# A change to a kernel

A Trainium2 kernel in raw Bass. Each change is traced through the code before it is run; then its result is given, and at the end why.

## The inputs

From the reference program:

~~~python
D_MODEL = 1024
BATCH = 1
SEQ = 256
DEPTH = 2
N_MIXERS = 2
N_ATTN_LAYERS = (DEPTH + 1) // 2
N_GDN_LAYERS = DEPTH // 2
D_FF = 2816
NORM_EPS = 1e-6
ATTN_Q_HEADS = 16
ATTN_KV_HEADS = 4
ATTN_HEAD_DIM = 64
ATTN_GROUP = ATTN_Q_HEADS // ATTN_KV_HEADS
WINDOW = 128
ATTN_BLOCK = 128
ROPE_DIM = ATTN_HEAD_DIM // 4
ROPE_THETA = 500000.0
ATTN_Q_W = ATTN_Q_HEADS * ATTN_HEAD_DIM
ATTN_KV_W = ATTN_KV_HEADS * ATTN_HEAD_DIM
ATTN_IN = ATTN_Q_W + 2 * ATTN_KV_W
GDN_HEADS = 8
GDN_DK = 128
GDN_DV = 128
GDN_CONV = 4
GDN_CHUNK = 64
GDN_QK_W = GDN_HEADS * GDN_DK
GDN_V_W = GDN_HEADS * GDN_DV
GDN_CONV_W = 2 * GDN_QK_W + GDN_V_W
GDN_IN = GDN_CONV_W + GDN_V_W + 2 * GDN_HEADS
kernel_name = "hybrid_swa_sink_gdn_macaron"
_drawn_inputs = setup_inputs
def setup_inputs(seed: int = 0) -> dict:
    key = jax.random.key(seed)
    ks = jax.random.split(key, 24)
    f32 = jnp.float32
    def nrm(k, shape, fan_in):
        return jax.random.normal(k, shape, f32) * (fan_in ** -0.5)
    def gain(k, shape):
        return 1.0 + 0.05 * jax.random.normal(k, shape, f32)
    x = jax.random.normal(ks[0], (BATCH, SEQ, D_MODEL), f32)
    positions = (jnp.arange(SEQ, dtype=jnp.int32)[None, :]
                 + jax.random.randint(ks[1], (BATCH, 1), 0, 4096, dtype=jnp.int32))
    dt = jnp.exp(jax.random.uniform(ks[17], (N_GDN_LAYERS, GDN_HEADS), f32, np.log(1e-3), np.log(1e-1)))
    return {
        "x": x,
        "positions": positions,
        "ffn1_norm": gain(ks[2], (DEPTH, D_MODEL)),
        "ffn1_w_gate_up": nrm(ks[3], (DEPTH, D_MODEL, 2 * D_FF), D_MODEL),
        "ffn1_w_down": nrm(ks[4], (DEPTH, D_FF, D_MODEL), D_FF),
        "mix_norm": gain(ks[5], (DEPTH, D_MODEL)),
        "ffn2_norm": gain(ks[6], (DEPTH, D_MODEL)),
        "ffn2_w_gate_up": nrm(ks[7], (DEPTH, D_MODEL, 2 * D_FF), D_MODEL),
        "ffn2_w_down": nrm(ks[8], (DEPTH, D_FF, D_MODEL), D_FF),
        "attn_w_in": nrm(ks[9], (N_ATTN_LAYERS, D_MODEL, ATTN_IN), D_MODEL),
        "attn_b_in": 0.02 * jax.random.normal(ks[10], (N_ATTN_LAYERS, ATTN_IN), f32),
        "attn_sinks": jax.random.normal(ks[11], (N_ATTN_LAYERS, ATTN_Q_HEADS), f32),
        "attn_w_out": nrm(ks[12], (N_ATTN_LAYERS, ATTN_Q_W, D_MODEL), ATTN_Q_W),
        "attn_b_out": 0.02 * jax.random.normal(ks[13], (N_ATTN_LAYERS, D_MODEL), f32),
        "gdn_w_in": nrm(ks[14], (N_GDN_LAYERS, D_MODEL, GDN_IN), D_MODEL),
        "gdn_conv_w": nrm(ks[15], (N_GDN_LAYERS, GDN_CONV, GDN_CONV_W), GDN_CONV),
        "gdn_A_log": jnp.log(jax.random.uniform(ks[16], (N_GDN_LAYERS, GDN_HEADS), f32, 1.0, 16.0)),
        "gdn_dt_bias": dt + jnp.log(-jnp.expm1(-dt)),
        "gdn_norm_w": gain(ks[18], (N_GDN_LAYERS, GDN_DV)),
        "gdn_w_out": nrm(ks[19], (N_GDN_LAYERS, GDN_V_W, D_MODEL), GDN_V_W),
        "final_norm": gain(ks[20], (D_MODEL,)),
    }
def setup_inputs(seed=0):
    import zlib
    import numpy as np
    out = dict(_drawn_inputs(seed))
    spreads = {}
    factors = {'gdn_norm_w': 2.681}
    for name, (base, spread) in spreads.items():
        noise = np.random.default_rng([zlib.crc32(name.encode()), seed]).standard_normal(out[name].shape)
        drawn = base * np.exp(spread * noise) if base else spread * noise
        out[name] = __import__('jax').numpy.asarray(drawn.astype(out[name].dtype))
    for name, factor in factors.items():
        out[name] = (out[name] * factor).astype(out[name].dtype)
    return out
~~~

## The kernel

This version passes the check below. Parts that the changes do not touch are left out, as marked.

~~~python
from contextlib import ExitStack
import numpy as np
import concourse.bass as bass
from concourse import mybir
ALU = mybir.AluOpType
ACT = mybir.ActivationFunctionType
F32 = mybir.dt.float32
F32R = mybir.dt.float32r
BF16 = mybir.dt.bfloat16
I32 = mybir.dt.int32
AX = mybir.AxisListType.X
P = 128
D = 1024
SEQ = 256
TT = SEQ // P
KT = D // P
# ... lines 17 to 20 left out
BANK = 512
# ... lines 22 to 24 left out
HQ, HKV, DH = 16, 4, 64
# ... lines 26 to 29 left out
GH, DK = 8, 128
HG = 4
# ... lines 32 to 36 left out
FFN_UNITS = GU_UNITS + DOWN_UNITS
ATT_IN_UNITS, OUT_UNITS = 6, D // (2 * P)
GDN_IN_UNITS = 4 * NG * 2
U_FFN = [0] * 4
# ... lines 41 to 45 left out
U_GDN = U_FFN[2] + FFN_UNITS
U_GDN_OUT = U_GDN + GDN_IN_UNITS
U_FFN[3] = U_GDN_OUT + OUT_UNITS
U_END = U_FFN[3] + FFN_UNITS
E_FFN, E_ATT, E_GDN = [0, 2, 3, 5], 1, 4
# ... lines 51 to 65 stand in the diff
HALF_PAIRS = PAIRS // 2
ITEMS = [(t, p) for c in range(2) for t in range(TT) for p in range(c * HALF_PAIRS, (c + 1) * HALF_PAIRS)]
# ... lines 68 to 87 left out
BIAS_STEP = 14
PIECE_STEP = {6: 0, 7: 4, 8: 8, 9: 12}
OUT_PARTS = {11: [(0, 1, 0, 0)], 12: [(0, 1, 0, 1)], 13: [(0, 1, 1, 0)], 14: [(0, 1, 1, 1)],
             15: [(1, 1, 0, 0)], 16: [(1, 1, 0, 1)], 17: [(1, 1, 1, 0), (0, 0, 0, 0), (0, 0, 0, 1)],
             18: [(1, 1, 1, 1), (0, 0, 1, 0), (0, 0, 1, 1)]}
CONV_BANKS = [(0, 1), (2, 3), (6, 7)]
KK_BANK, QK_BANK = [2, 3], [6, 7]
Y_BANK, Z_BANK, XT_BANK = [2, 3], [2, 3], [6, 7]
EARLY_Q, LATE_O = 2 * (len(LEVELS) - 1), 11
U_BANK, O_BANK, W_BANK, S_BANK, QS_BANK = [2, 6], [7, 3], 3, 6, 2
RHO, RK = 12, 13
# ... lines 99 to 106 left out
def build(nc, x, positions, ffn1_norm, ffn1_w_gate_up, ffn1_w_down, mix_norm, ffn2_norm,
# ... lines 108 to 111 left out
    with ctx:
        def sb(name, shape, dt=F32, where=ctx):
            return where.enter_context(nc.sbuf_tensor(name, shape, dt))
        def sem(name):
            return ctx.enter_context(nc.semaphore(name))
        sb("to_grid_0", [P, 96])
        x_sb = sb("x_sb", [P, TT, D])
        xT_hi = sb("xT_hi", [P, KT, SEQ], F32R)
        xT_lo = sb("xT_lo", [P, KT, SEQ], F32R)
        w_raw = [sb(f"w_raw{i}", [P, UNIT]) for i in range(RING)]
        w_hi = [sb(f"w_hi{i}", [P, UNIT], F32R) for i in range(RING)]
# ... lines 123 to 129 stand in the diff
        spare = sb("spare", [P, 1])
        mean_sq = sb("mean_sq", [P, TT])
        inv_ms = sb("inv_ms", [P, TT])
        rstd = sb("rstd", [P, TT])
# ... lines 134 to 172 left out
        with ExitStack() as gdn_mem:
            g_oT_hi = sb("g_oT_hi", [P, KT, SEQ], F32R, gdn_mem)
            g_oT_lo = sb("g_oT_lo", [P, KT, SEQ], F32R, gdn_mem)
            cT = [sb(f"{n}_T", [P, HG, SEQ], F32, gdn_mem) for n in "qkv"]
# ... lines 177 to 186 left out
            gates = sb("gates", [P, 10, TT, GH], F32, gdn_mem)
            sc = sb("sc", [P, 14, TT, HG], F32, gdn_mem)
            head_vec = sb("head_vec", [P, 3, GH], F32, gdn_mem)
# ... lines 190 to 203 left out
        bank = [ctx.enter_context(nc.psum_tensor(f"bank{i}", [P, BANK], F32)) for i in range(8)]
        ENTER_BANKS = [4, 2]
        FIRST_BANKS = [4, 0, 1, 3]
# ... lines 207 to 212 stand in the diff
        part_loaded = [[sem(f"part_loaded{u}_{j}") for j in range(4)] for u in range(FIRST)]
        first_hi = sem("first_hi")
# ... lines 215 to 219 left out
        unit_done = sem("unit_done")
# ... lines 221 to 223 left out
        ident_ready = sem("ident_ready")
        cols_psum = sem("cols_psum")
# ... lines 226 to 232 stand in the diff
        ssq_ready = sem("ssq_ready")
        inv_ready = sem("inv_ready")
        rstd_ready = sem("rstd_ready")
# ... lines 236 to 272 left out
        ba_psum = sem("ba_psum")
        ba_ready = sem("ba_ready")
# ... lines 275 to 280 stand in the diff
        z_silu = sem("z_silu")
        z_ready = sem("z_ready")
# ... lines 283 to 332 left out
        def wait_split(eng, u0, i=0):
            eng.wait_ge(split_ready, u0 + 1 + 4 * i)
# ... lines 335 to 358 left out
        def _(sp):
            def load(u0, i, src):
                if u0 >= RING or looped(i):
                    wait_split(sp, u0 - RING, i)
                for half in range(2):
                    dst, s = src(half)
# ... lines 365 to 445 left out
        def _(pool):
# ... lines 447 to 538 left out
            pool.wait_ge(rstd_ready, RSTD_FINAL + 1)
# ... lines 540 to 543 left out
        def _(act):
            def split_hi(u0, i=0):
                act.wait_ge(raw_loaded[u0 % RING], raw_wait(u0, i))
                if u0 >= RING:
                    act.wait_ge(unit_done, u0 - RING + 1 + 4 * i)
                act.activation(w_hi[u0 % RING][:], w_raw[u0 % RING][:], ACT.Copy).then_inc(hi_ready, 1)
            def parts_hi(u0):
                for j in range(4):
                    act.wait_ge(part_loaded[u0][j], 16)
                    at = slice(j * BANK, (j + 1) * BANK)
                    act.activation(w_hi[u0][:, at], w_raw[u0][:, at], ACT.Copy).then_inc(
                        part_hi if j < 3 else hi_ready, 1)
            def piece_hi_part(n, j):
                u0 = U_ATT + n
                act.wait_ge(raw_loaded[u0 % RING], raw_wait(u0, 0))
                act.wait_ge(unit_done, u0 - RING + 1)
                at = slice(j * BANK, (j + 1) * BANK)
                act.activation(w_hi[u0 % RING][:, at], w_raw[u0 % RING][:, at], ACT.Copy).then_inc(
                    piece_hi if j < 3 else hi_ready, 1)
            def square(e, t, src, junk):
                act.activation(junk, src, ACT.Square, accum_out=ssq[:, t:t + 1]).then_inc(ssq_ready, 1)
            def root(n, cols=slice(0, TT)):
                act.wait_ge(inv_ready, n)
                act.activation(rstd[:, cols], inv_ms[:, cols], ACT.Sqrt).then_inc(rstd_ready, 1)
            def enter_hi(e, ns=range(4)):
                for n in ns:
                    t, half = quarters(e)[n]
# ... lines 571 to 580 stand in the diff
                               ACT.Copy).then_inc(hT_hi_ready, 1)
            def gate_chunk(f, j, i, before):
                u, c = U_FFN[f] + 2 * j, NCH * f + j
                act.wait_ge(unit_done, u + 2 + 4 * i)
                for t in range(TT):
                    if c >= 2 or looped(i):
                        act.wait_ge(h_ready, 2 * (c - 2) + t + 1 + 4 * i)
                    act.activation(silu_g[j % 2][:, t, :], bank[gu_banks(j)[t]][:, 0:FC], ACT.Silu,
                                   scale=rstd[:, t:t + 1]).then_inc(silu_ready, 1)
# ... lines 590 to 594 left out
            def ffn(f):
# ... lines 596 to 606 left out
                if f == 3:
                    act.wait_ge(unit_done, U_FFN[3])
# ... lines 609 to 611 left out
                act.wait_ge(rstd_ready, RSTD_FFN[f])
# ... lines 613 to 641 left out
            for j in range(4):
                act.activation(xT_hi[:, j, 0:P], bank[FIRST_BANKS[j]][:, 0:P], ACT.Copy,
                               scale=norm_cols[:, norm_col(0, j):norm_col(0, j) + 1]).then_inc(
# ... lines 645 to 673 left out
            for s in range(STEPS + 3):
                for n, (c, t) in enumerate(OUTS):
                    if s == HI_STEP[n]:
                        act.wait_ge(oT_psum, n + 1)
                        act.activation(a_oT_hi[:, 4 * c:4 * c + 4, t * P:(t + 1) * P],
                                       bank[2 * c + t][:].rearrange("p (k n) -> p k n", k=4),
                                       ACT.Copy).then_inc(o_hi_ready, 1)
                if s < len(ITEMS):
# ... lines 682 to 687 left out
                    for h in range(2):
                        z = act.activation(pr[:, h, 0:keys], bank[6 + s % 2][:, h * keys:(h + 1) * keys], ACT.Exp,
                                           scale=DH ** -0.5, bias=sm_nmax[:, s, h:h + 1],
# ... lines 691 to 706 left out
                        piece_hi_part(n, s - first)
            for d in range(OUT_UNITS - 1):
# ... lines 709 to 720 stand in the diff
            act.dma_start(head_vec[:, 0, :], gdn_A_log[0:1, :].broadcast_to([P, GH])).then_inc(g_loaded, 16)
# ... lines 722 to 734 stand in the diff
                                           ACT.Copy, scale=conv_cols[:, col:col + 1])
                    z.then_inc(conv_first, 1)
                if part < 2:
                    split_hi(U_GDN + 2 * n + 4)
                    split_hi(U_GDN + 2 * n + 5)
                if meanwhile:
                    meanwhile()
                if part == 2:
                    split_hi(U_GDN + 2 * n + 4)
                act.wait_ge(conv_sum, HG * (3 * g + part + 1))
                act.activation(cT[part][:], cT[part][:], ACT.Silu).then_inc(conv_ready, 1)
# ... lines 746 to 752 left out
            def g_copy(g, f, dst):
                act.wait_ge(g_fill, FILLS_G * g + f + 1)
                act.activation(dst, bank[4 + f % 2][:].rearrange("p (h n) -> p h n", h=HG),
                               ACT.Copy).then_inc(g_evac_act, 1)
            def copy(ready, value, dst, b, signal):
                act.wait_ge(ready, value)
                act.activation(dst, bank[b][:].rearrange("p (h n) -> p h n", h=HG), ACT.Copy).then_inc(signal, 1)
            for g in range(NG):
                def b_and_a():
                    act.wait_ge(ba_psum, 1)
                    act.activation(ba_T[:], bank[6][:, 0:SEQ], ACT.Copy).then_inc(ba_ready, 1)
                def k_scaled():
                    act.wait_ge(k_scales, g + 1)
                    for h in range(HG):
                        z = act.activation(k_dec[:, h, :], bank[4][:, h * DK:(h + 1) * DK], ACT.Copy,
                                           scale=gates[:, 4, 0, HG * g + h:HG * g + h + 1])
                    z.then_inc(g_evac_k, 1)
                    for h in range(HG):
                        z = act.activation(k_w[:, h, :], bank[5][:, h * DK:(h + 1) * DK], ACT.Copy,
                                           scale=sc[:, 6, 1, h:h + 1])
                    z.then_inc(g_evac_k, 1)
                    for t in range(TT):
# ... lines 775 to 781 stand in the diff
                    act.wait_ge(gate_act, 3)
                    act.activation(gates[:, 9], gates[:, 8], ACT.Ln, bias=1.0).then_inc(gate_act, 1)
                    act.wait_ge(cum_psum, 1)
# ... lines 785 to 791 stand in the diff
                for t in range(TT):
                    squares(g, t, 0, g_evac_act)
                for t in range(TT):
                    act.wait_ge(decay_diff, TT * g + t + 1)
                    act.activation(Lm[t][:], Lm[t][:], ACT.Exp, scale=-1.0).then_inc(decay_exp, 1)
# ... lines 797 to 800 left out
                act.activation(sc[:, RHO:RK + 1], sc[:, 2:4], ACT.Sqrt).then_inc(kq_root, 1)
                conv(g, 2, k_scaled)
                split_hi(U_GDN + 8 * g + 9)
                for t in range(TT):
                    act.wait_ge(g_fill, FILLS_G * g + FILL_XO + t + 1)
                    act.activation(XT[t][:, 0:2, :], bank[4 + t][:, 0:2 * P].rearrange("p (h n) -> p h n", h=2),
                                   ACT.Copy).then_inc(g_evac_act, 1)
                act.wait_ge(unit_done, U_GDN + 8 * (g + 1))
                for t in range(TT):
# ... lines 810 to 816 stand in the diff
                for n in range(1, nl):
                    for t in range(TT):
                        act.wait_ge(XT_psum, TT * ((nl - 1) * g + n - 1) + t + 1)
                        act.activation(XT[t][:, 0:2, :], bank[XT_BANK[t]][:, 0:2 * P].rearrange("p (h n) -> p h n", h=2),
                                       ACT.Copy).then_inc(XT_copied, 1)
                    if n <= TT:
                        t = n - 1
                        act.wait_ge(g_fill, FILLS_G * g + FILL_V + t + 1)
                        for h in range(HG):
                            z = act.activation(v_beta[:, t, h, :], bank[4 + t][:, h * DK:(h + 1) * DK], ACT.Copy,
                                               scale=sc[:, 4, t, h:h + 1])
# ... lines 828 to 841 left out
                act.activation(sc[:, 7], sc[:, 11], ACT.Sqrt).then_inc(o_root, 1)
                split_hi(U_GDN + 8 * g + 10)
                for t in range(TT):
                    act.wait_ge(g_fill, FILLS_G * g + FILL_O + t + 1)
                    act.activation(g_oT_hi[:, HG * g:HG * (g + 1), t * P:(t + 1) * P],
                                   bank[4 + t][:].rearrange("p (h n) -> p h n", h=HG),
                                   ACT.Copy).then_inc(o_hi_ready, 1)
# ... lines 849 to 857 left out
            def final_scale(t, half):
# ... lines 859 to 861 left out
                act.activation(y_sb[:, t, at], y_sb[:, t, at], ACT.Copy,
                               scale=rstd[:, t:t + 1]).then_inc(y_ready[t][half], 1)
# ... lines 864 to 874 left out
        def _(dve):
# ... lines 876 to 880 left out
            def split_lo(u0, i=0):
                dve.wait_ge(hi_ready, u0 + 1 + 4 * i)
                dve.tensor_tensor(w_lo[u0 % RING][:], w_raw[u0 % RING][:], w_hi[u0 % RING][:].bitcast(F32),
                                  ALU.subtract).then_inc(split_ready, 1)
            def parts_lo(u0):
                for j in range(4):
                    at = slice(j * BANK, (j + 1) * BANK)
                    if j < 3:
                        dve.wait_ge(part_hi, 3 * (u0 - 1) + j + 1)
                    else:
                        dve.wait_ge(hi_ready, u0 + 1)
                    dve.tensor_tensor(w_lo[u0][:, at], w_raw[u0][:, at], w_hi[u0][:, at].bitcast(F32),
                                      ALU.subtract).then_inc(part_split if j < 3 else split_ready, 1)
# ... lines 894 to 904 left out
            def residual(e, n, factor):
                t, half = quarters(e)[n]
                acc = ATT_ACC if e == E_FFN[1] else ACC
                if n < 3:
                    dve.wait_ge(acc_done, 3 * (e - 1) + n + 1)
                else:
                    dve.wait_ge(unit_done, RESIDUAL_UNIT[e - 1])
# ... lines 912 to 927 stand in the diff
                dve.reciprocal(inv_ms[:, cols], mean_sq[:, cols]).then_inc(inv_ready, 1)
            def hT_lo_part(f, j, i):
                dve.wait_ge(hT_hi_ready, NCH * f + j + 1 + 2 * i)
                at = bass.ds((j + 2 * i) * BANK, BANK)
                dve.tensor_tensor(hT_lo[:, at], bank[4 + j % 2][:], hT_hi[:, at].bitcast(F32),
                                  ALU.subtract).then_inc(hT_lo_ready, 1)
            def gate_chunk(f, j, i, before):
                u, c = U_FFN[f] + 2 * j, NCH * f + j
                for t in range(TT):
# ... lines 937 to 939 left out
                    dve.scalar_tensor_tensor(h_row[j % 2][:, t, :], bank[gu_banks(j)[t]][:, FC:2 * FC],
                                             rstd[:, t:t + 1], silu_g[j % 2][:, t, :],
                                             ALU.mult, ALU.mult).then_inc(h_ready, 1)
                split_lo(u + 4, i)
                if before:
# ... lines 945 to 979 stand in the diff
                split_lo(u + RING - 1)
                dve.wait_ge(rstd_ready, RSTD_FFN[f])
# ... lines 982 to 1071 left out
            for s in range(STEPS + 4):
# ... lines 1073 to 1099 left out
                if BIAS_STEP <= s < BIAS_STEP + 4:
# ... lines 1101 to 1104 left out
                    dve.tensor_tensor(x_sb[:, t, at], x_sb[:, t, at], b_out[:, at], ALU.add).then_inc(bias_added, 1)
# ... lines 1106 to 1110 left out
                for n, (c, t) in enumerate(OUTS):
                    if s == LO_STEP[n]:
                        dve.wait_ge(o_hi_ready, n + 1)
                        dst = slice(t * P, (t + 1) * P)
                        dve.tensor_tensor(a_oT_lo[:, 4 * c:4 * c + 4, dst],
                                          bank[2 * c + t][:].rearrange("p (k n) -> p k n", k=4),
                                          a_oT_hi[:, 4 * c:4 * c + 4, dst].bitcast(F32),
                                          ALU.subtract).then_inc(o_lo_ready, 1)
            for d in range(OUT_UNITS - 2):
                split_lo(U_ATT_OUT + d + RING)
            dve.wait_ge(bias_added, 2 * TT)
# ... lines 1122 to 1132 stand in the diff
                    for h in range(HG):
                        if shift == 1 and h % 2 == 0:
                            dve.wait_ge(conv_first, 2 * (3 * g + part) + h // 2 + 1)
                        col = (CONV - 1 - shift) * 24 + part * 8 + HG * g + h
                        src = bank[CONV_BANKS[part][h // 2]]
                        z = dve.scalar_tensor_tensor(
                            cT[part][:, h, shift:SEQ], src[:, (h % 2) * SEQ:(h % 2 + 1) * SEQ - shift],
                            conv_cols[:, col:col + 1], cT[part][:, h, shift:SEQ], ALU.mult, ALU.add)
                        if shift == CONV - 1:
                            z.then_inc(conv_sum, 1)
                        elif h == HG - 1:
                            after(z)
                if part < 2 and split:
                    split_lo(U_GDN + 2 * n + 4)
                    if n:
                        split_lo(U_GDN + 2 * n + 5)
            def gate(ins):
                gsteps[0] += 1
                ins.then_inc(gate_dve, 1)
                return gsteps[0]
# ... lines 1153 to 1167 stand in the diff
                    dve.wait_ge(gate_dve, gate(dve.scalar_tensor_tensor(
                        gates[:, 6], gates[:, 5], 0.0, gates[:, 9], ALU.max, ALU.add)))
                    assert gate(dve.scalar_tensor_tensor(
                        gates[:, 1], gates[:, 6], -1.0, head_vec[:, 2, :].unsqueeze(1).broadcast_to([P, TT, GH]),
                        ALU.mult, ALU.mult)) == GATE_G
                    split_lo(U_GDN + 5)
# ... lines 1174 to 1181 stand in the diff
                    for h in range(HG):
                        z = dve.tensor_scalar(Lm[t][:, h, :], Lm[t][:, h, :],
                                              gates[:, 2, t, HG * g + h:HG * g + h + 1], 0.0,
                                              ALU.subtract, ALU.max)
# ... lines 1186 to 1191 stand in the diff
                after(dve.tensor_scalar(sc[:, 3], sc[:, 1], EPS, None, ALU.add))
                dve.reciprocal(sc[:, 2:4], sc[:, 2:4]).then_inc(kq_inv, 1)
                dve.wait_ge(kq_root, g + 1)
                after(dve.tensor_tensor(sc[:, 4], sc[:, RK], gates[:, 0, :, hs], ALU.mult))
# ... lines 1196 to 1205 left out
                for t in range(TT):
# ... lines 1207 to 1210 left out
                    dve.tensor_tensor(first_halves(t, 0), first_halves(t, 0),
                                      even_odd(ident[:].unsqueeze(1).broadcast_to([P, HG, P]), 0),
                                      ALU.add).then_inc(X_ready, 1)
# ... lines 1214 to 1260 left out
                for t in range(TT):
                    dve.wait_ge(o_hi_ready, 4 + TT * g + t + 1)
                    dst = slice(t * P, (t + 1) * P)
# ... lines 1264 to 1296 left out
            dve.wait_ge(rstd_ready, RSTD_FINAL + 2)
# ... lines 1298 to 1301 left out
        def _(pe):
            def products(out_ap, a, b, start, stop, **kw):
                pe.matmul(out_ap, a[0], b[0], start=start, stop=False, **kw)
                pe.matmul(out_ap, a[0], b[1], start=False, stop=False, **kw)
                return pe.matmul(out_ap, a[1], b[0], start=False, stop=stop, **kw)
            def xT(kt, t):
                at = slice(t * P, (t + 1) * P)
                return xT_hi[:, kt, at], xT_lo[:, kt, at]
            def ring(u0, at):
                return w_hi[u0 % RING][:, at], w_lo[u0 % RING][:, at]
            def enter(e, n):
# ... lines 1313 to 1333 stand in the diff
                if not by_parts:
                    wait_split(pe, u0, i)
                for t in range(TT):
                    if e is not None and (e or kh or t):
                        pe.wait_ge(xT_lo_ready, 4 * e + quarters(e).index((t, kh)) + 1)
# ... lines 1339 to 1350 left out
                    if t == TT - 1:
                        z.then_inc(unit_done, 1)
# ... lines 1353 to 1368 left out
            def out_unit(u0, d, n, operand, ready, e, acc=ACC):
                wait_split(pe, u0 + d)
                for m, (t, half) in enumerate(quarters(e)):
                    ready(2 * d, t)
                    for j in range(2):
                        kt = 2 * d + j
# ... lines 1375 to 1391 stand in the diff
            def ffn(f, e_next):
                gate_chunk(f, 0, 0)
                if f == 0:
                    pe.wait_ge(conv_loaded, 16)
                    pe.transpose(bank[5][:, 0:CONV_ROWS], conv_rows,
                                 ident[0:CONV_ROWS, 0:CONV_ROWS]).then_inc(cols_psum, 1)
# ... lines 1398 to 1403 left out
                for d in range(DOWN_UNITS):
                    out_unit(U_FFN[f] + GU_UNITS, d, DOWN_UNITS, hT,
                             lambda kt, t: pe.wait_ge(hT_lo_ready, NCH * f + kt // 2 + 1), e_next)
# ... lines 1407 to 1415 left out
            pe.transpose(bank[7][:, 0:NORM_ROWS], norm_rows, ident[0:NORM_ROWS, 0:NORM_ROWS]).then_inc(cols_psum, 1)
# ... lines 1417 to 1428 left out
            def q_part(ms):
                for m in ms:
                    kh, t, j = m // 8, m // 4 % 2, m % 4
# ... lines 1432 to 1522 left out
            for d in range(2, OUT_UNITS):
                out_unit(U_ATT_OUT, d, OUT_UNITS, att_o,
                         lambda kt, t: pe.wait_ge(o_lo_ready, 2 * (kt // HALF_PAIRS) + t + 1), E_FFN[1], ATT_ACC)
# ... lines 1526 to 1541 left out
            def channel_unit(u0, kh, banks, e=None, part=range(4 * HG)):
                wait_split(pe, u0)
                if e is not None:
                    pe.wait_ge(xT_lo_ready, 4 * e + quarters(e).index((TT - 1, kh)) + 1)
                for m in part:
                    h, j = m // 4, m % 4
                    kt = 4 * kh + j
                    z = products(bank[banks[h // 2]][:, (h % 2) * SEQ:(h % 2 + 1) * SEQ],
                                 ring(u0, slice(j * BANK + h * P, j * BANK + (h + 1) * P)),
                                 (xT_hi[:, kt, :], xT_lo[:, kt, :]),
                                 start=(kt == 0 and h % 2 == 0), stop=(kt == KT - 1),
# ... lines 1553 to 1558 stand in the diff
                    channel_unit(U_GDN + 8 * (g + 1), 0, CONV_BANKS[0], None, range(m, m + 1))
            def heads(b, a, m, ready=None):
                for h in range(HG):
                    z = pe.matmul(bank[b][:, h * P:(h + 1) * P], a(h), m(h), start=True, stop=True)
                return z
            def pairs(to, a, m):
# ... lines 1565 to 1573 left out
            q_T, k_T, v_T = cT
            nl = len(LEVELS)
            for g in range(NG):
# ... lines 1577 to 1584 stand in the diff
                    pe.wait_ge(O_ready, TT * g)
# ... lines 1586 to 1591 stand in the diff
                                     (xT_hi[:, kt, :], xT_lo[:, kt, :]), start=(kt == 0), stop=(kt == KT - 1))
                    z.then_inc(ba_psum, 1)
                channel_unit(u + 2, 0, CONV_BANKS[1])
                if g == 0:
                    pe.wait_ge(ba_ready, 1)
                    for t in range(TT):
                        z = pe.transpose(bank[7][:, tile[t]], ba_T[:, tile[t]], ident[:])
                    z.then_inc(dec_psum, 1)
                channel_unit(u + 3, 1, CONV_BANKS[1])
                if g == 0:
                    pe.wait_ge(gate_dve, GATE_G)
                    pe.wait_ge(g_masks, 1)
                    n = TT * GH
                    pe.matmul(bank[6][:, 0:n], upper[:], gates[:, 1].rearrange("p t h -> p (t h)"),
                              start=True, stop=True)
                    pe.matmul(bank[6][:, n:2 * n], ones[:], gates[:, 1].rearrange("p t h -> p (t h)"),
# ... lines 1608 to 1612 left out
                    g_transposes(g, t, lambda t, h: q_T[:, h, tile[t]])
                if g == 0:
                    pe.wait_ge(gate_dve, GATE_G + 2)
                    pe.wait_ge(cum_ready, 1)
                for kh in range(2):
                    channel_unit(u + 4 + kh, kh, CONV_BANKS[2])
                pe.wait_ge(conv_ready, 3 * g + 2)
                for t in range(TT):
                    g_transposes(g, FILL_K + t, lambda t, h: k_T[:, h, tile[t]])
                for t in range(TT):
                    heads(KK_BANK[t], lambda h: k_T[:, h, tile[t]],
# ... lines 1624 to 1717 left out
~~~

## The check

Each version is built for the chip and then run in the instruction-level simulator with its race detector on. The run must end, and the outputs must be finite and agree with the reference within bounds. A version can fail by a data race, a semaphore race, a deadlock, NaN or inf, wrong values, a read of memory that it has not written, or a refusal by the build. The simulator fills memory that was never written with NaN and refuses most reads of bytes that still belong to an earlier tile.

## Change 1, to the kernel above

~~~diff
--- before.py
+++ after.py
@@ -51,15 +51,15 @@
 GDN_COLS = [part * D + g * HG * DK for g in range(NG) for part in range(4)]
 ATT_COLS = [D, 0, BANK]
 A_LOADS, G_LOADS = 3, 4
-GATE_G = 7
+GATE_6, GATE_G, GATE_SUMS = 5, 9, 11
 NORM_ROWS, CONV_ROWS = 2 * 3 * KT, CONV * 3 * D // P
 def norm_col(e, kt):
     return (e % 3) * 2 * KT + (e // 3) * KT + kt
 def quarters(e):
-    if e in (E_GDN, 6):
+    if e == 6:
         return [(t, half) for t in range(TT) for half in range(2)]
     return [(t, half) for half in range(2) for t in range(TT)]
-RSTD_FFN, RSTD_ATT, RSTD_GDN, RSTD_FINAL = [1, 3, 4, 7], 2, 4, 7
+RSTD_FFN, RSTD_ATT, RSTD_GDN, RSTD_FINAL = [1, 3, 4, 6], 2, 5, 6
 RESIDUAL_UNIT = [U_ATT, U_FFN[1], U_FFN[2], U_GDN, U_FFN[3], U_END]
 PHASE_UNIT = [U_FFN[0], U_ATT, U_FFN[1], U_FFN[2], U_GDN, U_FFN[3]]
 ATT_BANKS = [(6, 7), (0, 1), (2, 3)]
@@ -123,7 +123,7 @@
         w_lo = [sb(f"w_lo{i}", [P, UNIT], F32R) for i in range(RING)]
         y_sb = sb("y_sb", [P, TT, D])
         ident = sb("ident", [P, P])
-        diag_rstd = sb("diag_rstd", [P, TT, P])
+        rstd_rows = sb("rstd_rows", [P, TT, P])
         norm_cols = sb("norm_cols", [P, NORM_ROWS])
         conv_cols = sb("conv_cols", [P, CONV_ROWS])
         ssq = sb("ssq", [P, TT])
@@ -207,6 +207,13 @@
         ACC = [(6, 7), (0, 1)]
         ATT_ACC = [(6, 0), (7, 1)]
         GATE_UP = [(6, 7), (0, 1), (2, 3)]
+        def enter_bank(e, n, j):
+            t, half = quarters(e)[n]
+            if e == E_GDN:
+                return bank[(4 + j // 2, 2 + j // 2, 5, 4)[n]][:, j * P:(j + 1) * P]
+            if e == 0 and n == 0:
+                return bank[FIRST_BANKS[j]][:, 0:P]
+            return bank[ENTER_BANKS[t] + half][:, j * P:(j + 1) * P]
         def gu_banks(j):
             return GATE_UP[0] if j == 0 else GATE_UP[1] if j % 2 else GATE_UP[2]
         raw_loaded = [sem(f"raw_loaded{i}") for i in range(RING)]
@@ -226,7 +233,10 @@
         cols_ready = sem("cols_ready")
         conv_cols_ready = sem("conv_cols_ready")
         resid_ready = sem("resid_ready")
-        diag_ready = sem("diag_ready")
+        rows_psum = sem("rows_psum")
+        rows_ready = sem("rows_ready")
+        early_hi = sem("early_hi")
+        early_lo = sem("early_lo")
         xT_psum = sem("xT_psum")
         xT_hi_ready = sem("xT_hi_ready")
         xT_lo_ready = sem("xT_lo_ready")
@@ -275,6 +285,7 @@
         gate_dve = sem("gate_dve")
         gate_act = sem("gate_act")
         dec_psum = sem("dec_psum")
+        conv_scaled = sem("conv_scaled")
         conv_first = sem("conv_first")
         conv_sum = sem("conv_sum")
         conv_ready = sem("conv_ready")
@@ -571,10 +582,12 @@
                     act.wait_ge(xT_psum, 4 * e + n + 1)
                     for j in range(4):
                         kt = 4 * half + j
-                        z = act.activation(xT_hi[:, kt, t * P:(t + 1) * P],
-                                           bank[ENTER_BANKS[t] + half][:, j * P:(j + 1) * P], ACT.Copy,
+                        z = act.activation(xT_hi[:, kt, t * P:(t + 1) * P], enter_bank(e, n, j), ACT.Copy,
                                            scale=norm_cols[:, norm_col(e, kt):norm_col(e, kt) + 1])
-                    z.then_inc(xT_hi_ready, 1)
+                        if j == 3:
+                            z.then_inc(xT_hi_ready, 1)
+                        elif e == E_GDN and n < 2 and j == 1:
+                            z.then_inc(early_hi, 1)
             def hT_hi_part(f, j, i):
                 act.wait_ge(hT_psum, NCH * f + j + 1 + 2 * i)
                 act.activation(hT_hi[:, bass.ds((j + 2 * i) * BANK, BANK)], bank[4 + j % 2][:],
@@ -709,12 +722,9 @@
                 split_hi(U_ATT_OUT + d + RING)
             ffn(1)
             ffn(2)
-            act.activation(spare[:], norm_cols[:, 0:1], ACT.Sqrt)
+            enter_hi(E_GDN)
             for t in range(TT):
-                act.wait_ge(resid_ready, 4 * (E_GDN - 1) + 2 * t + 2)
                 square(E_GDN, t, x_sb[:, t, :], y_sb[:, t, :])
-                root(RSTD_GDN + t + 1, slice(t, t + 1))
-            enter_hi(E_GDN)
             act.wait_ge(unit_done, U_GDN)
             act.dma_start(wba[:], gdn_w_in[0].rearrange("(t p) n -> p t n", p=P)[:, :, 4 * D:4 * D + 2 * GH]
                           ).then_inc(g_loaded, 16)
@@ -722,13 +732,17 @@
             act.dma_start(head_vec[:, 1, :], gdn_dt_bias[0:1, :].broadcast_to([P, GH])).then_inc(g_loaded, 16)
             act.dma_start(norm_w[:], gdn_norm_w[0:1, :].broadcast_to([P, DK])).then_inc(g_loaded, 16)
             split_hi(U_GDN + RING - 1)
+            root(RSTD_GDN)
+            act.wait_ge(rows_psum, 1)
+            act.activation(rstd_rows[:], bank[7][:, 0:TT * P].rearrange("p (t n) -> p t n", t=TT),
+                           ACT.Copy).then_inc(rows_ready, 1)
             act.wait_ge(wba_zero, 1)
             act.wait_ge(g_loaded, 16 * G_LOADS)
             act.activation(wba_hi[:, :, 0:2 * GH], wba[:], ACT.Copy).then_inc(wba_hi_ready, 1)
             def conv(g, part, meanwhile=None):
                 n = 4 * g + part
-                act.wait_ge(unit_done, U_GDN + 2 * n + 2)
                 for b in range(2):
+                    act.wait_ge(conv_scaled, 2 * (3 * g + part) + b + 1)
                     for h in (2 * b, 2 * b + 1):
                         col = (CONV - 1) * 24 + part * 8 + HG * g + h
                         z = act.activation(cT[part][:, h, :], bank[CONV_BANKS[part][b]][:, (h % 2) * SEQ:(h % 2 + 1) * SEQ],
@@ -775,7 +789,7 @@
                         g_copy(g, FILL_A + t, AT[t])
                 conv(g, 0, b_and_a if g == 0 else None)
                 if g == 0:
-                    act.wait_ge(gate_dve, 3)
+                    act.wait_ge(gate_dve, GATE_6)
                     act.activation(gates[:, 7], gates[:, 0], ACT.Exp, scale=-1.0).then_inc(gate_act, 1)
                     act.activation(gates[:, 8], gates[:, 6], ACT.Exp).then_inc(gate_act, 1)
                     act.activation(head_vec[:, 2, :], head_vec[:, 0, :], ACT.Exp).then_inc(gate_act, 1)
@@ -785,7 +799,7 @@
                     act.activation(cum_T[:], bank[7][0:TT * GH, 0:P], ACT.Copy).then_inc(cum_ready, 1)
                     act.wait_ge(cum_ready, 1)
                     act.dma_start(cum_dram, cum_T[:]).then_inc(cum_stored, 16)
-                    act.wait_ge(gate_dve, 9)
+                    act.wait_ge(gate_dve, GATE_SUMS)
                     act.activation(gates[:, 3], gates[:, 2], ACT.Exp).then_inc(gate_act, 1)
                     act.activation(gates[:, 4], gates[:, 5], ACT.Exp).then_inc(gate_act, 1)
                 conv(g, 1)
@@ -810,7 +824,7 @@
                     if g:
                         act.wait_ge(O_final, TT * g)
                     act.activation(y_sb[:, t, 0:HG * DK].rearrange("p (h n) -> p h n", h=HG), bank[t][:].rearrange("p (h n) -> p h n", h=HG),
-                                   ACT.Silu).then_inc(z_silu, 1)
+                                   ACT.Silu, scale=rstd[:, t:t + 1]).then_inc(z_silu, 1)
                 for t in range(TT):
                     g_copy(g, FILL_AQK + t, AqkT[t][:])
                 nl = len(LEVELS)
@@ -912,16 +926,22 @@
                 dve.scalar_tensor_tensor(x_sb[:, t, half * BANK:(half + 1) * BANK], bank[acc[t][half]][:],
                                          factor, x_sb[:, t, half * BANK:(half + 1) * BANK],
                                          ALU.mult, ALU.add).then_inc(resid_ready, 1)
-            def enter_lo(e, n):
+            def enter_lo(e, n, js=range(4)):
                 t, half = quarters(e)[n]
-                dve.wait_ge(xT_hi_ready, 4 * e + n + 1)
-                for j in range(4):
+                if e == E_GDN and js[-1] < 2:
+                    dve.wait_ge(early_hi, n + 1)
+                else:
+                    dve.wait_ge(xT_hi_ready, 4 * e + n + 1)
+                for j in js:
                     kt = 4 * half + j
                     z = dve.scalar_tensor_tensor(
-                        xT_lo[:, kt, t * P:(t + 1) * P], bank[ENTER_BANKS[t] + half][:, j * P:(j + 1) * P],
+                        xT_lo[:, kt, t * P:(t + 1) * P], enter_bank(e, n, j),
                         norm_cols[:, norm_col(e, kt):norm_col(e, kt) + 1],
                         xT_hi[:, kt, t * P:(t + 1) * P].bitcast(F32), ALU.mult, ALU.subtract)
-                z.then_inc(xT_lo_ready, 1)
+                    if j == 3:
+                        z.then_inc(xT_lo_ready, 1)
+                    elif e == E_GDN and n % 2:
+                        z.then_inc(early_lo, 1)
             def inverse_rms(count, cols=slice(0, TT)):
                 dve.wait_ge(ssq_ready, count)
                 after(dve.tensor_scalar(mean_sq[:, cols], ssq[:, cols], 1.0 / D, EPS, ALU.mult, ALU.add))
@@ -945,35 +965,35 @@
                     hT_lo_part(f, 0, i)
                     hT_lo_part(f, 1, i)
                 split_lo(u + 5, i)
-            def enter(e, factor, scaled=False):
-                if scaled:
-                    for t in range(TT):
-                        for half in range(2):
-                            residual(e, 2 * t + half, factor)
-                        inverse_rms(TT * e + t + 1, slice(t, t + 1))
-                        dve.wait_ge(rstd_ready, RSTD_GDN + t + 1)
-                        dve.tensor_scalar(diag_rstd[:, t, :], ident[:], rstd[:, t:t + 1], None,
-                                          ALU.mult).then_inc(diag_ready, 1)
-                    for n in range(4):
-                        enter_lo(e, n)
+            def enter(e, factor):
+                if e == E_GDN:
+                    for n in range(2):
+                        residual(e, n, factor)
+                    enter_lo(e, 0, range(2))
+                    enter_lo(e, 0, range(2, 4))
+                    enter_lo(e, 1, range(2))
+                    residual(e, 2, factor)
+                    enter_lo(e, 1, range(2, 4))
+                    residual(e, 3, factor)
+                    enter_lo(e, 2)
+                    enter_lo(e, 3)
+                    split_lo(PHASE_UNIT[e] + 2)
+                elif e:
+                    for n in range(3):
+                        residual(e, n, factor)
+                    enter_lo(e, 0)
+                    enter_lo(e, 1)
+                    residual(e, 3, factor)
+                    enter_lo(e, 2)
+                    enter_lo(e, 3)
                     split_lo(PHASE_UNIT[e] + 2)
                 else:
-                    if e:
-                        for n in range(3):
-                            residual(e, n, factor)
-                        enter_lo(e, 0)
-                        enter_lo(e, 1)
-                        residual(e, 3, factor)
-                        enter_lo(e, 2)
-                        enter_lo(e, 3)
-                        split_lo(PHASE_UNIT[e] + 2)
-                    else:
-                        enter_lo(e, 1)
-                        enter_lo(e, 2)
-                        parts_lo(1)
-                        enter_lo(e, 3)
-                        parts_lo(2)
-                    inverse_rms(TT * (e + 1))
+                    enter_lo(e, 1)
+                    enter_lo(e, 2)
+                    parts_lo(1)
+                    enter_lo(e, 3)
+                    parts_lo(2)
+                inverse_rms(TT * (e + 1))
             def ffn(f, factor):
                 u = U_FFN[f]
                 enter(E_FFN[f], factor)
@@ -1122,11 +1142,18 @@
             ffn(1, 1.0)
             ffn(2, 0.5)
             dve.wait_ge(conv_cols_ready, 1)
-            enter(E_GDN, 0.5, scaled=True)
+            enter(E_GDN, 0.5)
             split_lo(U_GDN + RING - 1)
             dve.wait_ge(wba_hi_ready, 1)
             dve.tensor_tensor(wba_lo[:, :, 0:2 * GH], wba[:], wba_hi[:, :, 0:2 * GH].bitcast(F32),
                               ALU.subtract).then_inc(wba_ready, 1)
+            def conv_scale(g, part):
+                dve.wait_ge(rows_ready, 1)
+                dve.wait_ge(unit_done, U_GDN + 2 * (4 * g + part) + 2)
+                for b in range(2):
+                    u = bank[CONV_BANKS[part][b]][:].rearrange("p (h n) -> p h n", h=2)
+                    dve.tensor_tensor(u, u, rstd_rows[:].rearrange("p t n -> p (t n)").unsqueeze(1).broadcast_to(
+                        [P, 2, SEQ]), ALU.mult).then_inc(conv_scaled, 1)
             def conv(g, part, split=True):
                 n = 4 * g + part
                 for shift in range(1, CONV):
@@ -1153,15 +1180,20 @@
             gsteps = [0]
             for g in range(NG):
                 hs = slice(HG * g, HG * (g + 1))
+                conv_scale(g, 0)
                 conv(g, 0)
                 if g == 0:
                     dve.wait_ge(dec_psum, 1)
                     dve.wait_ge(g_loaded, 16 * G_LOADS)
                     ba = bank[7][:, 0:TT * P].rearrange("p (t c) -> p t c", t=TT)
-                    gate(dve.tensor_tensor(gates[:, 5], ba[:, :, GH:2 * GH],
-                                           head_vec[:, 1, :].unsqueeze(1).broadcast_to([P, TT, GH]), ALU.add))
-                    dve.wait_ge(gate_dve, gate(dve.tensor_copy(gates[:, 0], ba[:, :, 0:GH])))
-                    gate(dve.scalar_tensor_tensor(gates[:, 6], gates[:, 5], -1.0, gates[:, 5], ALU.mult, ALU.min))
+                    for t in range(TT):
+                        gate(dve.scalar_tensor_tensor(gates[:, 5, t], ba[:, t, GH:2 * GH], rstd[:, t:t + 1],
+                                                      head_vec[:, 1, :], ALU.mult, ALU.add))
+                    for t in range(TT):
+                        last = gate(dve.tensor_scalar(gates[:, 0, t], ba[:, t, 0:GH], rstd[:, t:t + 1], None, ALU.mult))
+                    dve.wait_ge(gate_dve, last)
+                    assert gate(dve.scalar_tensor_tensor(
+                        gates[:, 6], gates[:, 5], -1.0, gates[:, 5], ALU.mult, ALU.min)) == GATE_6
                     dve.wait_ge(gate_act, 4)
                     dve.wait_ge(gate_dve, gate(dve.tensor_scalar(gates[:, 7], gates[:, 7], 1.0, None, ALU.add)))
                     gate(dve.reciprocal(gates[:, 0], gates[:, 7]))
@@ -1174,8 +1206,9 @@
                     dve.wait_ge(dec_psum, 2)
                     sums = bank[6][:, 0:2 * TT * GH].rearrange("p (s t h) -> p s t h", s=2, t=TT)
                     dve.wait_ge(gate_dve, gate(dve.tensor_copy(gates[:, 2], sums[:, 0])))
-                    gate(dve.tensor_tensor(gates[:, 5], sums[:, 1], gates[:, 2], ALU.subtract))
+                    assert gate(dve.tensor_tensor(gates[:, 5], sums[:, 1], gates[:, 2], ALU.subtract)) == GATE_SUMS
                     dve.wait_ge(gate_act, 6)
+                conv_scale(g, 1)
                 conv(g, 1, False)
                 for t in range(TT):
                     dve.wait_ge(R_loaded[t], 16 * (g + 1))
@@ -1186,6 +1219,7 @@
                     z.then_inc(decay_diff, 1)
                 for n in range(6, 8):
                     split_lo(U_GDN + 8 * g + n)
+                conv_scale(g, 2)
                 dve.wait_ge(g_evac_act, EVACS_G * g + 2)
                 dve.wait_ge(kq_ssq, TT * (g + 1))
                 dve.tensor_scalar(sc[:, 2], sc[:, 0], float(DK), float(DK) * EPS, ALU.mult, ALU.add)
@@ -1313,21 +1347,11 @@
                 t, half = quarters(e)[n]
                 if e == 0:
                     pe.wait_ge(x_loaded[t][half], 16)
-                elif e == E_GDN:
-                    pe.wait_ge(diag_ready, t + 1)
                 else:
                     pe.wait_ge(resid_ready, 4 * (e - 1) + n + 1)
                 for j in range(4):
                     kt = 4 * half + j
-                    if e == 0 and n == 0:
-                        dst = bank[FIRST_BANKS[j]][:, 0:P]
-                    else:
-                        dst = bank[ENTER_BANKS[t] + half][:, j * P:(j + 1) * P]
-                    src = x_sb[:, t, kt * P:(kt + 1) * P]
-                    if e == E_GDN:
-                        z = pe.matmul(dst, src, diag_rstd[:, t, :], start=True, stop=True)
-                    else:
-                        z = pe.transpose(dst, src, ident[:])
+                    z = pe.transpose(enter_bank(e, n, j), x_sb[:, t, kt * P:(kt + 1) * P], ident[:])
                 z.then_inc(xT_psum, 1)
             def in_unit(u0, i, kh, banks, e=None):
                 by_parts = u0 < FIRST and not looped(i)
@@ -1375,17 +1399,14 @@
                         z = products(bank[acc[t][half]][:], operand(kt, t),
                                      ring(u0 + d, slice(j * D + half * BANK, j * D + (half + 1) * BANK)),
                                      start=(kt == 0), stop=(kt == 2 * n - 1))
-                        if d == n - 1 and m == 2 and j == 0 and e not in (E_GDN, 6):
+                        if d == n - 1 and m == 2 and j == 0 and e != 6:
                             enter(e, 0)
                     if m == 3:
                         z.then_inc(unit_done, 1)
                     elif d == n - 1:
                         z.then_inc(acc_done, 1)
-                        if m == 2 and e not in (E_GDN, 6):
+                        if m == 2 and e != 6:
                             enter(e, 1)
-                if d == n - 1 and e == E_GDN:
-                    for m in range(4):
-                        enter(e, m)
             def hT(kt, t):
                 at = slice(kt * SEQ + t * P, kt * SEQ + (t + 1) * P)
                 return hT_hi[:, at], hT_lo[:, at]
@@ -1553,6 +1574,29 @@
                                  skip_group_check=True)
                     if m == 4 * HG - 1:
                         z.then_inc(unit_done, 1)
+            def entered_channel_unit(u0, kh, banks):
+                wait_split(pe, u0)
+                for j in range(4):
+                    kt = 4 * kh + j
+                    if j < 3:
+                        pe.wait_ge(early_lo, 3 * kh + j + 1)
+                    else:
+                        pe.wait_ge(xT_lo_ready, 4 * E_GDN + 2 * kh + 2)
+                    for h in range(HG):
+                        z = products(bank[banks[h // 2]][:, (h % 2) * SEQ:(h % 2 + 1) * SEQ],
+                                     ring(u0, slice(j * BANK + h * P, j * BANK + (h + 1) * P)),
+                                     (xT_hi[:, kt, :], xT_lo[:, kt, :]),
+                                     start=(kt == 0 and h % 2 == 0), stop=(kt == KT - 1), skip_group_check=True)
+                    if j == 3:
+                        z.then_inc(unit_done, 1)
+                    elif kh == 0 and j < 2:
+                        enter(E_GDN, 2 + j)
+            def rstd_in_rows():
+                pe.wait_ge(rstd_ready, RSTD_GDN)
+                for t in range(TT):
+                    z = pe.matmul(bank[7][:, t * P:(t + 1) * P], rstd[:, t:t + 1].broadcast_to([P, P]), ident[:],
+                                  start=True, stop=True)
+                z.then_inc(rows_psum, 1)
             def between(g, n, behind):
                 if g < NG - 1:
                     m = 2 * (n - 1) + behind
@@ -1577,8 +1621,9 @@
                 u = U_GDN + 8 * g
                 tile = [slice(t * P, (t + 1) * P) for t in range(TT)]
                 if g == 0:
-                    channel_unit(u, 0, CONV_BANKS[0], E_GDN)
-                    channel_unit(u + 1, 1, CONV_BANKS[0], E_GDN)
+                    entered_channel_unit(u, 0, CONV_BANKS[0])
+                    entered_channel_unit(u + 1, 1, CONV_BANKS[0])
+                    rstd_in_rows()
                 else:
                     channel_unit(u, 0, CONV_BANKS[0], None, range(EARLY_Q, 4 * HG))
                     channel_unit(u + 1, 1, CONV_BANKS[0], None, range(LATE_O))
@@ -1586,6 +1631,7 @@
                     o_transposes(g - 1)
                     channel_unit(u + 1, 1, CONV_BANKS[0], None, range(LATE_O, 4 * HG))
                 if g == 0:
+                    pe.wait_ge(rows_ready, 1)
                     pe.wait_ge(wba_ready, 1)
                     for kt in range(KT):
                         z = products(bank[6][:, 0:SEQ], (wba_hi[:, kt, :], wba_lo[:, kt, :]),
~~~

### Trace

1. Hunks in order.
- Constants: `GATE_6, GATE_G, GATE_SUMS = 5, 9, 11`; `quarters(E_GDN)` becomes half-major; `RSTD_*` are renumbered.
- `diag_rstd` becomes `rstd_rows`, same shape.
- `enter_bank` gives E_GDN banks 4/5, 2/3, 5 and 4 for n = 0..3.
- Semaphores: `diag_ready` goes; `rows_psum`, `rows_ready`, `early_hi`, `early_lo` and `conv_scaled` come.
- ACT: `enter_hi` increments `early_hi`; squares follow `enter_hi`; one `root(RSTD_GDN)`; bank 7 is copied to `rstd_rows`; `conv` waits `conv_scaled`; gate waits are renumbered; z Silu takes `scale=rstd`.
- DVE: `enter_lo` by parts; new E_GDN order in `enter`; `conv_scale` rewrites the conv banks in place; gates are scaled by `rstd` per t.
- PE: plain transposes for E_GDN, two of them inside the last down unit; `entered_channel_unit`, `rstd_in_rows`, and a wait on `rows_ready`.

2. Counters. Gate steps: two (t=0,1) for gates 5, two for gates 0, then gates 6 = 5 = GATE_6. The add is 6, reciprocal 7, the gates[:, 6] update 8, gates[:, 1] 9 = GATE_G, copy 10, subtract 11 = GATE_SUMS. PE's `GATE_G + 2` is 11. `rstd_ready` runs ffn0 1, att 2, ffn1 3, ffn2 4, GDN 5, ffn3 6, with the final ones at 7 and 8. `inverse_rms(10)` agrees with two squares per entry. The numbers close.

3. Squares without `resid_ready`. ACT's `enter_hi` for n=3 waits `xT_psum` 20, PE sent that after `resid_ready` 16, so x_sb is final before `square` reads it. Closed by `act.wait_ge(xT_psum, 4 * e + n + 1)`.

4. Entry on PE for n=0 and n=1. In the last down unit of ffn(2), the half-major order gives m = 0..3 as (t,half) = (0,0), (1,0), (0,1), (1,1). With `ACC = [(6, 7), (0, 1)]` the banks are 6, 0, 7, 1. After m=2, j=0, `enter(E_GDN, 0)` waits `resid_ready` 13 and writes bank 4 (j=0,1) and bank 5 (j=2,3). After m=2, `enter(E_GDN, 1)` waits 14 and writes banks 2 and 3. Were banks 4 and 5 still being read for hT? The last down unit waited `hT_lo_ready` for its last chunk, and DVE issues that after every earlier chunk's read of banks 4 and 5. Banks 2 and 3 were consumed before the hT transposes. No conflict here.

5. Early halves. ACT raises `early_hi` to 1 after n=0, j=1 and to 2 after n=1, j=1. DVE then reads bank 4 while ACT reads bank 5, and bank 2 while ACT reads bank 3. The Trainium skill's page on PSUM makes two engines in one bank an error, and these are different banks. `enter_lo(0, range(2, 4))` waits `xT_hi_ready` 17. Held apart.

6. DVE's E_GDN order, with effects:
- residual 0 (bank 6), residual 1 (bank 0);
- `enter_lo(e, 0, ...)` for j=0..3;
- `enter_lo(e, 1, range(2))`: n%2 is 1, so `early_lo` goes to 1 and 2;
- residual 2 (bank 7);
- `enter_lo(e, 1, range(2, 4))`: `early_lo` 3 and `xT_lo_ready` 18;
- residual 3, then `enter_lo` 2 and 3.
Residual 3 waits `unit_done` ≥ U_GDN and reads `bank[acc[t][half]]` with t=1, half=1, which is bank 1.

7. PE after the down unit: `entered_channel_unit(u, 0, CONV_BANKS[0])`, and CONV_BANKS[0] is (0, 1). First trip: `wait_split(pe, u0)`, then j=0 waits `early_lo` ≥ 1. The h loop writes bank 0 for h=0,1 and bank 1 for h=2,3; at h=2 `start=(kt == 0 and h % 2 == 0)` is true, so it overwrites. Is anything forcing residual 3 to have read bank 1 by then?
- `early_lo` 1 comes from n=1, j=0, which DVE issues before residual 2, two more `enter_lo` instructions and residual 3.
- `wait_split` asks for U_GDN's split. The E_GDN branch of `enter` itself ends with `split_lo(PHASE_UNIT[e] + 2)`, and splits count in order, so units U_GDN and U_GDN+1 are split before `enter`. It does not cover residual 3.
- `enter(E_GDN, 2)` waits `resid_ready` 15, and `enter(E_GDN, 3)` waits 16, but they are called after the j=0 and j=1 products. The first wait that covers residual 3 follows two rounds of writes into bank 1.
So the PE write to bank 1 and DVE's read of bank 1 in residual 3 have no order between them. Lines 1526 to 1541 of the PE stream are left out; the old code needed no such wait there, since its entry waited on `diag_ready`, which followed all residuals.

8. Size of it: residual 3 must follow residual 2 and two `enter_lo` reads, while PE has only six h=0,1 products before it reaches bank 1. The (t=1, half=1) sum can be overwritten, and both engines can be in bank 1 at once, which the same skill page says the hardware does not arbitrate. Bank 0 is safe, since residual 1 precedes `early_lo` 1.

9. Banks 5 and 4 for n=2, 3: DVE's reads for n=0 precede `early_lo` 1, and PE writes bank 5 only after that wait. Closed.

10. `rstd_in_rows`: out[m, n] = sum over k of rstd[k]·ident[k, n] = rstd[n], so every partition gets the row. Bank 7 was last read by residual 2, before `resid_ready` 15. PE's later transposes of `ba_T` into bank 7 follow `pe.wait_ge(rows_ready, 1)`. Ordered.

11. `conv_scale`: one PSUM tensor input plus one from SBUF, fp32 output, legal. The in-place write is followed on DVE by reads that wait `conv_first`, which ACT raises after `conv_scaled`. Values run 1,2 then 3,4 and 5,6, and 7 to 12 for g=1. No cycle appears: `rows_ready` needs ACT's root, whose inputs need only DVE's `enter`.

12. Weighing: counts, legality and the wait chains hold, but bank 1 is written by the first channel unit while residual 3's read of it is ordered by nothing printed. The race detector should report this first; wrong sums would be its consequence. Forecast: a data race between PE and DVE on bank 1.

Verdict before the run: it fails with a data race (chance of passing: 7 in 100).

### Result

The version failed with a data race.

~~~text
PsumBankConflict: PSUM bank conflict (core 0): DVE READ(bank1) and the earlier PE WRITE(bank1) both use PSUM bank 1, partitions 0-31, and nothing orders them: the earlier instruction is PE instruction #3030 and engine DVE is only synchronized with PE instructions through #3018.
Prior Instruction I-5819 :  PE Matmult out=[dt.float32@bank1_set+256:[[512, 128], [1, 256]]] in=[dt.float32r@xT_hi_set:[[2048, 128], [1, 256]], dt.float32r@w_lo1_set+384:[[2048, 128], [1, 128]]] start_tensor_calc=False stop_tensor_calc=False tile_size=(128, 128) tile_position=(0, 0) 
Current Instruction I-2844 : DVE TensorScalarPtr wait:S[unit_done]>=109 out=[dt.float32@x_sb_set+1536:[[2048, 128], [1, 512]]] in=[dt.float32@bank1_set:[[512, 128], [1, 512]], 0.5, dt.float32@x_sb_set+1536:[[2048, 128], [1, 512]]] op0=AluOpType.mult reverse0=False op1=AluOpType.add reverse1=False apply_transpose=False is_tensor_scalar_addr=False is_scalar_tensor_tensor=True is_tensor_tensor_scan=False negate_second_output=False  update:S[resid_ready]++1
~~~

## Trying a fix

Step 7 found it. The DVE instruction waiting `unit_done` >= 109 is residual 3, reading all of bank 1; PE #3030 writes the bank's upper half, `h = 3`. A repair can make PE wait for `resid_ready` 4 * E_GDN = 16 at `kt == 0`, `h == 2`, leaving bank 0's products early.

~~~diff
--- before.py
+++ after.py
@@ -1584,4 +1584,6 @@
                         pe.wait_ge(xT_lo_ready, 4 * E_GDN + 2 * kh + 2)
                     for h in range(HG):
+                        if kt == 0 and h == 2:
+                            pe.wait_ge(resid_ready, 4 * E_GDN)
                         z = products(bank[banks[h // 2]][:, (h % 2) * SEQ:(h % 2 + 1) * SEQ],
                                      ring(u0, slice(j * BANK + h * P, j * BANK + (h + 1) * P)),
~~~

Residual 3 raises `resid_ready` to 16 once its read of bank 1 ends, so PE's first product there follows it. No cycle arises: residual 3 needs only the finished down unit and the entries n = 0 and 1, all issued earlier on PE. Later increments of the semaphore come from DVE in order. The remaining risk is a second fault behind this one, in `conv_scale` or among left-out lines; the printed chains there close. Chance of passing: 86 in 100.

The patched version passed the check.

The run confirms that the wait closes the race and that no second fault hid behind it in the check; the patched version was not run on a chip. It is a cure and orders what sharing bank 1 requires. It gives up part of the overlap: PE, being in order, holds the h=2 products and all behind them until residual 3 is done. So the wait need not stand exactly at `h == 2`: the same wait before the first `entered_channel_unit` would also close the race, but it would hold bank 0's products too.

## Why change 1 failed

The Trainium skill's page on PSUM gives the rule: a TensorE write and a VectorE read of one bank and quadrant must not meet. Here the write could also overwrite a sum not yet read. Before the change, PE's last entry waited for `diag_ready` 2, which followed all four residuals. By that page a collision on the chip raises an error and can give wrong data; the failing version was not run on a chip.

The trace in hindsight. The forecast was right, and steps 6 to 8 decided it with the reported pair.

Loose, though it changes nothing in the conclusion: step 7, "`diag_ready`, which followed all residuals": only its value 2 did; value 1 followed residuals 0 and 1.

Step 4 on banks 2 and 3, and step 7 on the splits of U_GDN and U_GDN+1, rest partly on left-out lines; step 7 named lines 1526 to 1541 as unseen. The message settles that nothing unseen orders the pair. The counts of step 2 and the orders of steps 10 and 11 stand in the patched version, which passes.

To carry over. When a change replaces an entry wait that followed every accumulator read with finer per-part waits, list the PSUM banks that the next matmuls write and check that each bank's last read is covered by a wait that comes before the first matmul into it.
